# A change to a kernel

A Trainium2 kernel in raw Bass for eight cores. Each change is traced through the code before it is run; then its result is given, and at the end why.

## The inputs

From the reference program:

~~~python
D_MODEL = 1024
BATCH = 1
SEQ = 512
DEPTH = 1
MLA_HEADS = 8
MLA_NOPE = 64
MLA_ROPE = 32
MLA_V = 64
Q_LORA = 384
KV_LORA = 256
ROPE_THETA = 10000.0
MLA_QK = MLA_NOPE + MLA_ROPE
MLA_WIDTH = MLA_HEADS * MLA_V
DIL_HEADS = 8
DIL_HEAD_DIM = 64
DIL_PATTERNS = ((128, 1), (512, 4), (2048, 16))
DIL_WIDTH = DIL_HEADS * DIL_HEAD_DIM
BLOCK = 128
N_BRANCH = 2
D_FF = 4 * D_MODEL
LN_EPS = 1e-5
RMS_EPS = 1e-6
NEG = -1e30
ALPHA = (2 * DEPTH) ** 0.25
BETA = (8 * DEPTH) ** -0.25
SPLITS = (Q_LORA,
          Q_LORA + KV_LORA,
          Q_LORA + KV_LORA + MLA_ROPE,
          Q_LORA + KV_LORA + MLA_ROPE + 3 * DIL_WIDTH)
IN_WIDTH = Q_LORA + KV_LORA + MLA_ROPE + 3 * DIL_WIDTH + N_BRANCH * D_MODEL
kernel_name = 'hybrid_mla_dilated_gated_deepnorm'
_drawn_inputs = setup_inputs
def setup_inputs(seed: int = 0) -> dict:
    key = jax.random.key(seed)
    ks = jax.random.split(key, 20)
    f32 = jnp.float32
    def nrm(k, shape, fan_in, scale=1.0):
        return jax.random.normal(k, shape, f32) * (fan_in ** -0.5) * scale
    def gain(k, shape):
        return 1.0 + 0.02 * jax.random.normal(k, shape, f32)
    def small(k, shape):
        return 0.02 * jax.random.normal(k, shape, f32)
    L_ = DEPTH
    return {
        'x': jax.random.normal(ks[0], (BATCH, SEQ, D_MODEL), f32),
        'w_in': nrm(ks[1], (L_, D_MODEL, IN_WIDTH), D_MODEL),
        'b_gate': small(ks[2], (L_, N_BRANCH, D_MODEL)),
        'g_q_a': gain(ks[3], (L_, Q_LORA)),
        'w_uq': nrm(ks[4], (L_, Q_LORA, MLA_HEADS * MLA_QK), Q_LORA),
        'g_kv_a': gain(ks[5], (L_, KV_LORA)),
        'w_ukv': nrm(ks[6], (L_, KV_LORA, MLA_HEADS * (MLA_NOPE + MLA_V)), KV_LORA),
        'w_o_mla': nrm(ks[7], (L_, MLA_WIDTH, D_MODEL), MLA_WIDTH, BETA),
        'w_o_dil': nrm(ks[8], (L_, DIL_WIDTH, D_MODEL), DIL_WIDTH, BETA),
        'w_out': nrm(ks[9], (L_, D_MODEL, D_MODEL), D_MODEL, BETA),
        'ln1_g': gain(ks[10], (L_, D_MODEL)),
        'ln1_b': small(ks[11], (L_, D_MODEL)),
        'w_ff1': nrm(ks[12], (L_, D_MODEL, D_FF), D_MODEL, BETA),
        'w_ff2': nrm(ks[13], (L_, D_FF, D_MODEL), D_FF, BETA),
        'ln2_g': gain(ks[14], (L_, D_MODEL)),
        'ln2_b': small(ks[15], (L_, D_MODEL)),
    }
def setup_inputs(seed=0):
    import zlib
    import numpy as np
    out = dict(_drawn_inputs(seed))
    spreads = {}
    factors = {'b_gate': 8.0,
     'g_q_a': 8.0,
     'w_uq': 2.756,
     'g_kv_a': 8.0,
     'ln1_g': 8.055,
     'ln1_b': 7.835,
     'ln2_g': 8.24,
     'ln2_b': 8.232}
    for name, (base, spread) in spreads.items():
        noise = np.random.default_rng([zlib.crc32(name.encode()), seed]).standard_normal(out[name].shape)
        drawn = base * np.exp(spread * noise) if base else spread * noise
        out[name] = __import__('jax').numpy.asarray(drawn.astype(out[name].dtype))
    for name, factor in factors.items():
        out[name] = (out[name] * factor).astype(out[name].dtype)
    return out
~~~

## The kernel

This version passes the check below. Parts that the changes do not touch are left out, as marked.

~~~python
from contextlib import ExitStack
import numpy as np
import concourse.bass as bass
from concourse import mybir
F32 = mybir.dt.float32
F32R = mybir.dt.float32r
ALU = mybir.AluOpType
ACT = mybir.ActivationFunctionType
AX = mybir.AxisListType
P = 128
D, S, DFF = 1024, 512, 4096
NCORES = 8
OWN = S // NCORES
RANGE = 2 * OWN
KD, KF = D // P, DFF // P
NT = S // P
DKEYS = 384
ND = DKEYS // P
HEADS, NOPE, ROPE, VD = 8, 64, 32, 64
QK, HALF = NOPE + ROPE, ROPE // 2
PAIRS = HEADS // 2
QL, KVL = 384, 256
NQL, NKVL = QL // P, KVL // P
KVR = KVL + ROPE
DW = HEADS * 64
# ... lines 26 to 28 left out
NEG = -1e30
ALPHA = 2.0 ** 0.25
MLA_SCALE, DIL_SCALE = QK ** -0.5, 64 ** -0.5
SLOPES = [2.0 ** (-8.0 * (i + 1) / HEADS) for i in range(HEADS)]
PATTERNS = ((128, 1), (512, 4), (2048, 16))
FB = 1024
NFB = DFF // FB
FT = FB // P
WIDTHS = [("ident", P), ("fold", OWN), ("average", P), ("difference", P), ("dist", DKEYS), ("count", DKEYS), ("slope", PAIRS),
          ("cos_k", NT * HALF), ("sin_k", NT * HALF), ("cos_q", HALF), ("sin_q", HALF)]
AT, _at = {}, 0
# ... lines 40 to 44 left out
COL_GQ, COL_GKV, COL_BG = 0, NQL, NQL + NKVL
# ... lines 46 to 58 left out
""".split()]
UNITS = ([("lora", k) for k in range(KD)] + [("dv", i) for i in range(KD // 2)] + [("dqk", k) for k in range(KD - 2)]
         + [("uq", k) for k in range(NQL)] + [("dqk", k) for k in range(KD - 2, KD)] + [u for u in MIDDLE if u[0] in ("z", "ukv", "o")]
# ... lines 62 to 80 stand in the diff
ORDER += _units("lora", 0, KD) + [("lora_end", 0)]
ORDER += _units("dv", 0, 1) + [("lora_norm", 0)] + _units("dv", 1, KD // 2) + [("dv_end", 0)]
ORDER += _units("dqk", 0, 2) + [("kv_t", 0)] + _units("dqk", 2, 4) + [("qa_t", 0)] + _units("dqk", 4, 6)
ORDER += _units("uq", 0, NQL) + [("uq_end", 0)] + _units("dqk", 6, KD) + [("dqk_end", 0)]
ORDER += [("unit", UN[_u]) if _u in UN else _u for _u in MIDDLE] + _units("out", 0, KD) + [("norm", 0), ("norm_end", 0)]
for _b in range(NFB):
    ORDER += _units("ff1", _b * KD, _b * KD + 4)
    if _b:
        ORDER += [("hidden", _b - 1)]
# ... lines 90 to 120 stand in the diff
    own = list(range(base + parity, base + RANGE, 2))
    near = [t for t in range(base - RANGE, base + RANGE) if t >= 0 and t not in own]
    far = [t for t in range(0, max(base - RANGE, 0)) if t % 2 == parity]
    first = own + near + far
    assert len(first) <= DKEYS
    return np.array(first + [t for t in range(S) if t not in first])
def constants(core):
# ... lines 128 to 130 left out
    t[:, AT["fold"]] = np.tile(np.eye(OWN), (2, 1))
    rows = np.tile(order[:OWN], 2)[:, None]
# ... lines 133 to 145 left out
    own = np.tile(ang[:OWN], (2, 1))
# ... lines 147 to 149 left out
def causal_mask(core):
    order = tokens_of(core)
    return np.where(order[None, :] <= np.tile(order[:OWN], 2)[:, None], 0.0, NEG).astype(np.float32)
def layer_kernel(nc, a, out):
    st, early = ExitStack(), ExitStack()
    with st:
        def sb(name, shape, dt=F32, stack=st):
            return stack.enter_context(nc.sbuf_tensor(name, shape, dt))
# ... lines 158 to 166 stand in the diff
        cst_l = sb("constants", [P, LASTING])
        identr = sb("identity_rounded", [P, P], F32R)
# ... lines 169 to 174 stand in the diff
        qat = sb("q_a_t", [P, NQL, 2, OWN], F32R, early)
        vd = sb("dil_values", [P, ND, 2, DW], F32R, early)
# ... lines 177 to 181 left out
        qr3 = sb("q_rotary_t", [3 * ROPE, HEADS * OWN], F32R, early)
        qbm = sb("mla_queries_t", [P, PAIRS, 2, P], F32R, early)
# ... lines 184 to 205 stand in the diff
        mv = sb("mean_variance_of_halves", [P, 2, 2])
        mvd = sb("mean_variance_difference", [P, 2, 4])
        std = sb("deviation", [P, 2, 3])
        bank = [st.enter_context(nc.psum_tensor(f"bank{n}", [P, 512], F32)) for n in range(8)]
        def const(name):
            at = AT[name]
            return cst_l[:, at] if at.stop <= LASTING else cst_a[:, at.start - LASTING:at.stop - LASTING]
        ident, fold = const("ident"), const("fold")
# ... lines 214 to 229 left out
        raw_in = [sem(f"raw_in{n}") for n in range(NRAW + NLATE)]
        cst_in, cols_in, rows_in, mask_in = sem("cst_in"), sem("cols_in"), [sem(f"rows_in{n}") for n in range(2)], sem("mask_in")
        w_high, w_high_vector, w_low, w_low_pool, unit_done = (sem(n) for n in ("w_high", "w_high_vector", "w_low", "w_low_pool", "unit_done"))
        eps_set, zero_set = sem("eps_set"), sem("zero_set")
        qa_half, qa_sum, qa_sq, qa_dev, qa_normed = sem("qa_half"), sem("qa_sum"), sem("qa_sq"), sem("qa_dev"), sem("qa_normed")
        kv_read, kv_dev, kv_normed, k_rot = sem("kv_read"), sem("kv_dev"), sem("kv_normed"), sem("k_rot")
        dv_high, dv_low, dq_read, dk_high, dk_low = sem("dv_high"), sem("dv_low"), sem("dq_read"), sem("dk_high"), sem("dk_low")
        kvt_ps, kvt_high, kvt_low = sem("kvt_ps"), sem("kvt_high"), sem("kvt_low")
        qat_ps, qat_high, qat_low = sem("qat_ps"), sem("qat_high"), sem("qat_low")
        uq_read, q_rot, dqt_ps, dqt_high, dqt_low = sem("uq_read"), sem("q_rot"), sem("dqt_ps"), sem("dqt_high"), sem("dqt_low")
        qt_ps, qt_high, qt_low = sem("qt_ps"), sem("qt_high"), sem("qt_low")
# ... lines 241 to 253 stand in the diff
        def load(u):
            kind, n = u
            rows = slice(n * P, (n + 1) * P)
# ... lines 257 to 270 left out
                j = n % PAIRS
                return [(0, a[("w_o_dil", "w_o_mla")[n // PAIRS]][0][j * P:(j + 1) * P, :])]
# ... lines 273 to 289 stand in the diff
            RAW_COUNT[u] = _count[SLOT[n]]
        def raw_place(u):
# ... lines 292 to 298 stand in the diff
        def parts(u):
            src = raw_place(u)
# ... lines 301 to 315 stand in the diff
                    sp.wait_ge(pv_ps, PAIRS)
                elif SLOT[n] - NRAW in AFTER_LAST:
                    sp.wait_ge(sc_ps, 2 * PAIRS)
                for first, src in load(u):
                    sp.dma_start(raw_place(u)[:, first:first + src.shape[1]], src).then_inc(raw_in[SLOT[n]], 16)
                if n == SLOT.index(NRAW + AFTER_VALUES.start):
                    sp.wait_ge(pv_ps, PAIRS)
# ... lines 323 to 329 stand in the diff
                    sp.dma_start(cst_a[:, :], a["const"][:, LASTING:CONST_W]).then_inc(cst_in, 16)
                    sp.dma_start(cols[:, :], a["cols"]).then_inc(cols_in, 16)
            sp.wait_ge(rows_set, 2)
            sp.dma_start(out[:, 0:S], rows[0:OWN, 1, :]).then_inc(out_done, 16)
            sp.wait_ge(out_done, 32)
        @block.gpsimd
# ... lines 336 to 344 stand in the diff
            for q in (qbd, qbm):
                nc.gpsimd.memset(q[:, :, :, :].rearrange("p j s n -> p (j s n)").bitcast(F32), 0.0).then_inc(zero_set, 1)
            pool.dma_start(maskr[:, :], a["mask"]).then_inc(mask_in, 16)
            pool.dma_start(identr[:, :], a["const"][:, AT["ident"]]).then_inc(mask_in, 16)
            def dilated_bias(j):
# ... lines 350 to 354 left out
                nc.gpsimd.tensor_scalar(bias[:, j % 2, :], const("dist"), const("slope")[:, j:j + 1], None, ALU.mult).then_inc(pchain, 1)
                pool.wait_ge(pchain, j + 1)
                nc.gpsimd.tensor_tensor(bias[:, j % 2, :], bias[:, j % 2, :], const("count"), ALU.add).then_inc(bias_set, 1)
            def residual():
                pool.wait_ge(rows_in[0], 16 * 5)
# ... lines 360 to 366 stand in the diff
                elif kind == "max" and n + 2 < PAIRS:
# ... lines 368 to 371 left out
        def _(act):
            copy = ACT.Copy
# ... lines 374 to 381 stand in the diff
                ins.then_inc(w_high, 1)
            def done(kind, n):
                act.wait_ge(unit_done, UN[(kind, n)] + 1)
# ... lines 385 to 449 left out
            def exp(g):
# ... lines 451 to 454 left out
                src, factor = (prob[:, n, 0:w], 1.0) if g < PAIRS else (bank[n][:, :], MLA_SCALE)
                nc.scalar.activation(prob[:, n, 0:w], src, ACT.Exp, bias=nm[:, n:n + 1], scale=factor,
                                     accum_out=rs[:, n:n + 1]).then_inc(exp_set, 1)
            def p_split(g):
                w = DKEYS if g < PAIRS else S
                act.wait_ge(pt_ps, g + 1)
                if g >= 2:
                    act.wait_ge(pv_ps, g - 1)
                nc.scalar.activation(pt(g)[:, 0, 0:w], bank[2 + g % 2][:, 0:w], copy).then_inc(pt_high, 1)
            def pv_out(g):
# ... lines 465 to 496 stand in the diff
            def ff1_end(b):
# ... lines 498 to 515 stand in the diff
                    lora_norm()
# ... lines 517 to 538 left out
                elif kind == "pv_out":
                    pv_out(n)
                elif kind == "z_end":
# ... lines 542 to 549 stand in the diff
                    ff1_end(n)
                elif kind == "hidden":
                    hidden(n)
        @block.vector
        def _(dve):
            links = [0]
            def link(ins):
                links[0] += 1
                ins.then_inc(dchain, 1)
                dve.wait_ge(dchain, links[0])
            def low(dst, src, high, signal):
                nc.vector.tensor_tensor(dst, src, high.bitcast(F32), ALU.subtract).then_inc(signal, 1)
            def prep(u):
# ... lines 563 to 572 stand in the diff
                low(lo[:, cl:], src[:, cl:], high[:, cl:], w_low)
# ... lines 574 to 640 left out
            def maximum(g):
                n, w = g % 2, DKEYS if g < PAIRS else S
                dve.wait_ge(sc_ps, g + 1)
                if g < PAIRS:
# ... lines 645 to 649 left out
                    src = prob[:, n, 0:w]
# ... lines 651 to 653 left out
                else:
                    src = bank[n][:, :]
# ... lines 656 to 659 left out
            def scale(g):
                n, w = g % 2, DKEYS if g < PAIRS else S
                dve.wait_ge(exp_set, g + 1)
                link(nc.vector.reciprocal(rr[:, n:n + 1], rs[:, n:n + 1]))
                nc.vector.tensor_scalar(prob[:, n, 0:w], prob[:, n, 0:w], rr[:, n:n + 1], None, ALU.mult).then_inc(p_set, 1)
            def p_split(g):
# ... lines 666 to 676 stand in the diff
                if e < 2:
                    dve.wait_ge(cols_in, 16)
                    b_gate = cols[:, COL_BG + e * KD:COL_BG + (e + 1) * KD].unsqueeze(2).broadcast_to([P, KD, OWN])
                    nc.vector.tensor_tensor(zt[:, e, :].rearrange("p (k n) -> p k n", k=KD), ps.rearrange("p (k n) -> p k n", k=KD),
                                            b_gate, ALU.add).then_inc(zt_read, 1)
                elif e == 2:
                    dve.wait_ge(gate_set, 2)
                    nc.vector.tensor_tensor(mb[:, :], ps, zt[:, 1, :], ALU.mult).then_inc(zt_read, 1)
                else:
                    for c in range(2):
                        cs = slice(c * S // 2, (c + 1) * S // 2)
# ... lines 688 to 713 stand in the diff
                buf = rows[:, n, :]
                dve.wait_ge(stat_ps, n + 1)
# ... lines 716 to 721 left out
                dve.wait_ge(dev_set, n + 1)
                link(nc.vector.reciprocal(std[:, n, 2:3], std[:, n, 1:2]))
# ... lines 724 to 748 stand in the diff
                    lora_norm()
# ... lines 750 to 767 left out
                elif kind == "scale":
# ... lines 769 to 778 stand in the diff
                    norm(n)
                elif kind == "norm_end":
# ... lines 781 to 794 stand in the diff
                return ins
            def three(out_, stationary, moving, first, last):
# ... lines 797 to 799 left out
            def lora(k, slot):
# ... lines 801 to 806 left out
            def dv(i, slot):
# ... lines 808 to 813 left out
            def dqk(k, slot):
# ... lines 815 to 822 left out
            def uq(k, slot):
                if k == 0:
                    pe.wait_ge(kvt_low, NKVL + 1)
                    pe.wait_ge(qat_low, NQL)
                for b, cs in ((6, slice(0, HEADS * NOPE)), (7, slice(HEADS * NOPE, HEADS * QK))):
# ... lines 828 to 886 stand in the diff
                pe.wait_ge(kv_normed, NT)
# ... lines 888 to 918 left out
            def latent(i):
# ... lines 920 to 922 left out
                if j == 0:
                    split(("ukv", n))
                if i < 3:
# ... lines 926 to 932 stand in the diff
                    else:
                        stationary, moving = lambda s: kvt[:, k, s, j * P:(j + 1) * P], lambda m: ring[:, slot, m, k * DW:(k + 1) * DW]
                    ins = three(bank[UKV_BANK[i]][:, :], stationary, moving, k == 0, k == NKVL - 1)
                ins.then_inc(unit_done if j == PAIRS - 1 else ukv_ps, 1)
# ... lines 937 to 967 left out
            def pv(g):
# ... lines 969 to 975 stand in the diff
                j, v, tiles = g % PAIRS, (vd, vm)[g // PAIRS], (ND, NT)[g // PAIRS]
                for t in range(tiles):
# ... lines 978 to 980 left out
            def z_t(e):
                if e == 0:
                    pe.wait_ge(qt_low, 3)
                else:
                    pe.wait_ge(zt_read, e)
# ... lines 986 to 1028 stand in the diff
                    unit(n)
                elif kind == "kv_t":
# ... lines 1031 to 1054 left out
def kernel(**inputs):
# ... lines 1056 to 1059 left out
    w_ukv = np.asarray(inputs["w_ukv"]).reshape(1, KVL, HEADS, NOPE + VD)
    shared["w_ukv"] = np.concatenate([w_ukv[..., :NOPE].reshape(1, KVL, DW), w_ukv[..., NOPE:].reshape(1, KVL, DW)], axis=2)
# ... lines 1062 to 1068 stand in the diff
        own = dict(shared, x_t=np.ascontiguousarray(x[order].T), mask=causal_mask(core), const=constants(core),
                   x_own=np.concatenate([x[order[:OWN], :S], x[order[:OWN], S:]]))
# ... lines 1071 to 1078 left out
~~~

## The check

Each version is built for the chip and then run in the instruction-level simulator with its race detector on. The run must end, and the outputs must be finite and agree with the reference within bounds. A version can fail by a data race, a semaphore race, a deadlock, NaN or inf, wrong values, a read of memory that it has not written, or a refusal by the build. The simulator fills memory that was never written with NaN and refuses most reads of bytes that still belong to an earlier tile.

## Change 1, to the kernel above

~~~diff
--- before.py
+++ after.py
@@ -62,19 +62,28 @@
          + [("out", k) for k in range(KD)] + [("ff1", i) for i in range(NFB * KD)] + [("ff2", k) for k in range(KF)])
 UN = {u: n for n, u in enumerate(UNITS)}
 UNIT_W = {"lora": C_DQ, "uq": HEADS * QK}
-NRING = 6
+RINGED = ("lora", "dv", "dqk", "uq", "ukv")
+RING_UNITS = [u for u in UNITS if u[0] in RINGED]
+RN = {u: n for n, u in enumerate(RING_UNITS)}
+NRING = 5
 LAG = 1
-NORM_FIRST = 2
-NRAW, NLATE = 9, 10
-LOADS = []
+NRAW, NLATE = 11, 20
+LOADS, SPLITS = [], []
 for _n, _u in enumerate(UNITS):
     if _n < KD:
         LOADS.append(("x", _n))
+        SPLITS.append(("x", _n))
     LOADS.append(_u)
+    if _u in RN:
+        SPLITS.append(_u)
 LN = {u: n for n, u in enumerate(LOADS)}
+SN = {u: n for n, u in enumerate(SPLITS)}
 AHEAD = NRING - LAG
 UKV_BANK = [2, 3, 4, 2, 3, 4, 2, 3]
-POOL_LOW, POOL_LOW_FF2, VECTOR_HIGH = 0.38, 0.345, 96
+POOL_LOW, VECTOR_HIGH = 0.38, 96
+def place_of(tile):
+    return (tile % (KD // 2)) * 2 + tile // (KD // 2)
+BY_PLACE = sorted(range(KD), key=place_of)
 ORDER = []
 def _units(kind, lo, hi):
     return [("unit", UN[(kind, n)]) for n in range(lo, hi)]
@@ -90,31 +99,27 @@
     ORDER += _units("ff1", _b * KD + 4, (_b + 1) * KD) + [("ff1_end", _b)]
 ORDER += _units("ff2", 0, 4) + [("hidden", NFB - 1)] + _units("ff2", 4, KF) + [("norm", 1), ("norm_end", 1)]
 _steps, ORDER, _split = ORDER, [], 0
-def _split_to(unit):
+def _split_to(n):
     global _split, ORDER
-    end = LN[UNITS[min(unit, len(UNITS) - 1)]] + 1
+    end = SN[RING_UNITS[min(n, len(RING_UNITS) - 1)]] + 1
     ORDER += [("split", n) for n in range(_split, end)]
     _split = max(_split, end)
 _split_to(AHEAD - 1)
-_at = 0
 for _step in _steps:
-    if _step == ("z_t", 3):
-        _split_to(_at + NRING)
     ORDER.append(_step)
-    if _step[0] == "unit":
-        _at = _step[1]
-        if _at not in range(UN[("out", KD - NORM_FIRST)], UN[("out", KD - 1)] + 1):
-            _split_to(_at + AHEAD)
-    elif _step == ("norm", 0):
-        _split_to(_at + AHEAD - NORM_FIRST + 1)
-    elif _step == ("norm_end", 0):
-        _split_to(_at + NRING)
-AFTER_SCORES, AFTER_VALUES, AFTER_LAST = range(0, 5), range(5, 6), range(6, NLATE)
+    if _step[0] == "unit" and UNITS[_step[1]] in RN:
+        _split_to(RN[UNITS[_step[1]]] + AHEAD)
+AFTER_RING, AFTER_SCORES, AFTER_VALUES, AFTER_LAST = range(0, 10), range(10, 15), range(15, 16), range(16, NLATE)
 SLOT, BEFORE = list(range(NRAW)), [None] * NRAW
 for _kind, _n in ORDER:
-    _late = {("max", PAIRS - 1): AFTER_SCORES, ("pv_out", PAIRS - 1): AFTER_VALUES, ("max", 2 * PAIRS - 1): AFTER_LAST}.get((_kind, _n), ())
-    SLOT += [NRAW + _s for _s in _late] + ([SLOT[_n]] if _kind == "split" else [])
-    BEFORE += [None for _s in _late] + ([_n] if _kind == "split" else [])
+    _late = {("latent", 2 * PAIRS - 1): AFTER_RING, ("max", PAIRS - 1): AFTER_SCORES, ("pv_out", PAIRS - 1): AFTER_VALUES,
+             ("max", 2 * PAIRS - 1): AFTER_LAST}.get((_kind, _n), ())
+    SLOT += [NRAW + _s for _s in _late]
+    BEFORE += [None for _s in _late]
+    _left = SPLITS[_n] if _kind == "split" else UNITS[_n] if _kind == "unit" and UNITS[_n] not in RN else None
+    if _left is not None:
+        SLOT.append(SLOT[LN[_left]])
+        BEFORE.append(_left)
 def tokens_of(core):
     r, parity = divmod(core, 2)
     base = RANGE * r
@@ -158,9 +163,9 @@
         def sem(name):
             return st.enter_context(nc.semaphore(name))
         raw = sb("raw_loads", [P, NRAW, FB])
-        ring = sb("weight_parts", [P, NRING, 2, FB], F32R)
-        xs = sb("x_own", [P, KD, 2, OWN], F32R)
-        ot = sb("attention_out_t", [P, 2 * PAIRS, 2, OWN], F32R)
+        xs = sb("x_own_parts", [P, KD, 2, OWN], F32R)
+        xo = sb("x_own", [P, KD, OWN])
+        ot = sb("attention_out_t", [P, 2 * PAIRS, OWN])
         zraw = sb("projection_halves", [P, 2, FB])
         zt = sb("gates_t", [P, 2, KD * OWN])
         mb = sb("mixed_b", [P, KD * OWN])
@@ -169,6 +174,7 @@
         maskr = sb("causal_mask_rounded", [P, S], F32R)
         cols = sb("columns", [P, COLS_W])
         eps = sb("eps", [P, 2])
+        ring = sb("weight_parts", [P, NRING, 2, FB], F32R, early)
         kd = sb("dil_keys_t", [P, PAIRS, 2, DKEYS], F32R, early)
         qbd = sb("dil_queries_t", [P, PAIRS, 2, P], F32R, early)
         qa = sb("q_a_then_bias", [P, 2, QL], F32, early)
@@ -184,22 +190,20 @@
         cst_a = sb("attention_constants", [P, CONST_W - LASTING], F32, early)
         stat = sb("row_statistics", [P, 32], F32, early)
         early.close()
-        late = sb("late_raw_loads", [P, AFTER_SCORES.stop * FB])
-        sb("gap", [P, (PAIRS * 2 * (DKEYS + P) + 2 * QL + NQL * 2 * OWN) - AFTER_SCORES.stop * FB])
+        late_r = sb("late_raw_loads_of_ring", [P, len(AFTER_RING) * FB])
+        late = sb("late_raw_loads", [P, len(AFTER_SCORES) * FB])
+        sb("gap", [P, (PAIRS * 2 * (DKEYS + P) + 2 * QL + NQL * 2 * OWN) - len(AFTER_SCORES) * FB])
         late_v = sb("late_raw_loads_of_values", [P, len(AFTER_VALUES) * FB])
         res = sb("residual", [P, S])
         lng1 = sb("ln1_gain", [P, S])
         lnb1 = sb("ln1_bias", [P, S])
         lng2 = sb("ln2_gain", [P, S])
         late_k = sb("late_raw_loads_of_keys", [P, len(AFTER_LAST) * FB])
-        ff = sb("hidden_t", [P, KF, 2, OWN], F32R)
-        mixt = sb("mixed_t", [P, KD, 2, OWN], F32R)
-        ht = sb("h_t", [P, KD, 2, OWN], F32R)
+        ff = sb("hidden_t", [P, KF, OWN])
+        mixt = sb("mixed_t", [P, KD * OWN])
+        ht = sb("h_t", [P, KD * OWN])
         ma = sb("mixed_a", [P, KD * OWN])
-        relu = sb("relu", [P, 2, FT * OWN])
-        fsq = sb("relu_squared", [P, 2, FT * OWN])
         rows = sb("rows", [P, 2, S])
-        half = sb("other_half", [P, 2, S])
         hres = sb("h_residual", [P, S])
         lnb2 = sb("ln2_bias", [P, S])
         bns = sb("bn_statistics", [P, 2, 6])
@@ -241,13 +245,12 @@
         ukv_ps, ukv_high, ukv_low = sem("ukv_ps"), sem("ukv_high"), sem("ukv_low")
         bias_set, sc_ps, sc_read, max_set, exp_set, p_set = (sem(n) for n in ("bias_set", "sc_ps", "sc_read", "max_set", "exp_set", "p_set"))
         pt_ps, pt_high, pt_low = sem("pt_ps"), sem("pt_high"), sem("pt_low")
-        pv_ps, o_high, o_low = sem("pv_ps"), sem("o_high"), sem("o_low")
-        z_read, z_read_dve, zt_ps, zt_read, gate_set = sem("z_read"), sem("z_read_dve"), sem("zt_ps"), sem("zt_read"), sem("gate_set")
-        mix_set, mix_high, mix_low = sem("mix_set"), sem("mix_high"), sem("mix_low")
-        half_set, res_set, res_read, stat_set, stat_ps, var_set, dev_set = (
-            sem(n) for n in ("half_set", "res_set", "res_read", "stat_set", "stat_ps", "var_set", "dev_set"))
-        rows_set, ht_ps, ht_high, ht_low = sem("rows_set"), sem("ht_ps"), sem("ht_high"), sem("ht_low")
-        f_read, f_read_dve, f_ps, relu_set, f_sq, f_high, f_low = (sem(n) for n in ("f_read", "f_read_dve", "f_ps", "relu_set", "f_sq", "f_high", "f_low"))
+        pv_ps, o_set = sem("pv_ps"), sem("o_set")
+        z_read, zt_ps, zt_read, gate_set, mix_set = sem("z_read"), sem("zt_ps"), sem("zt_read"), sem("gate_set"), sem("mix_set")
+        res_set, res_read, stat_set, stat_ps, var_set, dev_set = (
+            sem(n) for n in ("res_set", "res_read", "stat_set", "stat_ps", "var_set", "dev_set"))
+        rows_set, ht_ps, ht_first, ht_second = sem("rows_set"), sem("ht_ps"), sem("ht_first"), sem("ht_second")
+        f_read, f_ps, f_set = sem("f_read"), sem("f_ps"), sem("f_set")
         out_done = sem("out_done")
         dchain, pchain = sem("vector_chain"), sem("pool_chain")
         w_in = a["w_in"][0]
@@ -273,17 +276,18 @@
             if kind == "ff1":
                 b, k = divmod(n, KD)
                 return [(0, a["w_ff1"][0][k * P:(k + 1) * P, b * FB:(b + 1) * FB])]
-            name = {"uq": "w_uq", "out": "w_out", "ff2": "w_ff2"}[kind]
+            if kind == "out":
+                k = BY_PLACE[n]
+                return [(0, a["w_out"][0][k * P:(k + 1) * P, :])]
+            name = {"uq": "w_uq", "ff2": "w_ff2"}[kind]
             return [(0, a[name][0][rows, :])]
         def row_vectors(queue, n, gain, shift):
             for c in range(2):
                 b, cs = slice(c * OWN, (c + 1) * OWN), slice(c * S, (c + 1) * S)
                 queue.dma_start(gain[b, :], a[f"ln{n}_g"][:, cs].broadcast_to([OWN, S])).then_inc(rows_in[n - 1], 16)
                 queue.dma_start(shift[b, :], a[f"ln{n}_b"][:, cs].broadcast_to([OWN, S])).then_inc(rows_in[n - 1], 16)
-        def h_tiles(s):
-            return ht[:, :, s, :].rearrange("p (c k) n -> p k c n", c=2)
-        def mixed(buf, c):
-            return buf[:, c * S // 2:(c + 1) * S // 2].rearrange("p (k n) -> p k n", k=KD // 2)
+        def own_tile(buf, tile):
+            return buf[:, place_of(tile) * OWN:(place_of(tile) + 1) * OWN]
         RAW_COUNT, _count = {}, [0] * (NRAW + NLATE)
         for n, u in enumerate(LOADS):
             _count[SLOT[n]] += 16 * len(load(u))
@@ -292,7 +296,7 @@
             slot = SLOT[LN[u]]
             if slot < NRAW:
                 return raw[:, slot, :]
-            for places, buf in ((AFTER_SCORES, late), (AFTER_VALUES, late_v), (AFTER_LAST, late_k)):
+            for places, buf in ((AFTER_RING, late_r), (AFTER_SCORES, late), (AFTER_VALUES, late_v), (AFTER_LAST, late_k)):
                 if slot - NRAW in places:
                     first = (slot - NRAW - places.start) * FB
                     return buf[:, first:first + FB]
@@ -301,15 +305,21 @@
             if u[0] == "x":
                 return src[:, 0:S], xt[:, u[1], 0, :], xt[:, u[1], 1, :], 0, P
             w = UNIT_W.get(u[0], FB)
-            r = UN[u] % NRING
-            return src[:, 0:w], ring[:, r, 0, 0:w], ring[:, r, 1, 0:w], VECTOR_HIGH, int(w * (POOL_LOW_FF2 if u[0] == "ff2" else POOL_LOW))
+            r = RN[u] % NRING
+            return src[:, 0:w], ring[:, r, 0, 0:w], ring[:, r, 1, 0:w], VECTOR_HIGH, int(w * POOL_LOW)
+        def before(u):
+            return UN[RING_UNITS[RN[u] - NRING]] + 1 if RN[u] >= NRING else None
         block = st.enter_context(nc.Block())
         @block.sync
         def _(sp):
             for n, u in enumerate(LOADS):
-                if BEFORE[n] is not None:
-                    sp.wait_ge(w_low, BEFORE[n] + 1)
-                    sp.wait_ge(w_low_pool, BEFORE[n] + 1)
+                if BEFORE[n] in SN:
+                    sp.wait_ge(w_low, SN[BEFORE[n]] + 1)
+                    sp.wait_ge(w_low_pool, SN[BEFORE[n]] + 1)
+                elif BEFORE[n] is not None:
+                    sp.wait_ge(unit_done, UN[BEFORE[n]] + 1)
+                elif SLOT[n] - NRAW in AFTER_RING:
+                    sp.wait_ge(unit_done, UN[("ukv", 1)] + 1)
                 elif SLOT[n] - NRAW in AFTER_SCORES:
                     sp.wait_ge(sc_read, PAIRS)
                 elif SLOT[n] - NRAW in AFTER_VALUES:
@@ -323,7 +333,7 @@
                     sp.dma_start(res[:, :], a["x_own"]).then_inc(rows_in[0], 16)
                     row_vectors(sp, 1, lng1, lnb1)
                 if u == ("ff1", 2 * KD):
-                    sp.wait_ge(o_low, 2 * 2 * PAIRS)
+                    sp.wait_ge(o_set, 2 * 2 * PAIRS)
                     row_vectors(sp, 2, lng2, lnb2)
                 if u == ("lora", KD - 1):
                     sp.dma_start(cst_l[:, :], a["const"][:, 0:LASTING]).then_inc(cst_in, 16)
@@ -336,9 +346,11 @@
         def _(pool):
             def prep(u):
                 src, high, lo, _, c = parts(u)
-                pool.wait_ge(w_high, LN[u] + 1)
-                if u[0] != "x":
-                    pool.wait_ge(w_high_vector, UN[u] + 1)
+                pool.wait_ge(w_high, SN[u] + 1)
+                if u[0] == "x":
+                    nc.gpsimd.tensor_copy(xo[:, u[1], :], src[:, 0:OWN])
+                else:
+                    pool.wait_ge(w_high_vector, RN[u] + 1)
                 nc.gpsimd.tensor_tensor(lo[:, 0:c], src[:, 0:c], high[:, 0:c].bitcast(F32), ALU.subtract).then_inc(w_low_pool, 1)
             nc.gpsimd.memset(eps[:, 0:1], RMS_EPS).then_inc(eps_set, 1)
             nc.gpsimd.memset(eps[:, 1:2], LN_EPS).then_inc(eps_set, 1)
@@ -360,7 +372,7 @@
                 nc.gpsimd.tensor_scalar(res[:, :], res[:, :], ALPHA, None, ALU.mult).then_inc(res_set, 1)
             for kind, n in ORDER:
                 if kind == "split":
-                    prep(LOADS[n])
+                    prep(SPLITS[n])
                 elif kind == "uq_end":
                     dilated_bias(0)
                     dilated_bias(1)
@@ -374,8 +386,8 @@
             def prep(u):
                 src, high, _, c, _ = parts(u)
                 act.wait_ge(raw_in[SLOT[LN[u]]], RAW_COUNT[u])
-                if u[0] != "x" and UN[u] >= NRING:
-                    act.wait_ge(unit_done, UN[u] - NRING + 1)
+                if u[0] != "x" and before(u):
+                    act.wait_ge(unit_done, before(u))
                 ins = nc.scalar.activation(high[:, c:], src[:, c:], copy)
                 if u[0] == "x":
                     ins = nc.scalar.activation(xs[:, u[1], 0, :], src[:, 0:OWN], copy)
@@ -465,32 +477,26 @@
                 act.wait_ge(pv_ps, g + 1)
                 for i in range(2):
                     b, o = slice(64 * i, 64 * i + 64), P * (g % 4) + 64 * i
-                    nc.scalar.activation(ot[b, g, 0, :], bank[4][b, o:o + OWN], copy).then_inc(o_high, 1)
+                    nc.scalar.activation(ot[b, g, :], bank[4][b, o:o + OWN], copy).then_inc(o_set, 1)
             def z_end(e):
                 done(("z", "z", "o", "o")[e], (KD - 1, 2 * KD - 1, PAIRS - 1, 2 * PAIRS - 1)[e])
                 if e >= 2:
                     act.wait_ge(zt_ps, e - 1)
-                for n in range(2 if e < 3 else 1):
-                    nc.scalar.activation(zraw[:, e % 2, n * 512:(n + 1) * 512], bank[6 + n][:, :], copy).then_inc(z_read, 1)
+                w = S if e < 3 else S // 2
+                for c in range(S // w):
+                    nc.scalar.activation(zraw[:, e % 2, c * w:(c + 1) * w], bank[6 + e % 2][:, c * w:(c + 1) * w], copy).then_inc(z_read, 1)
             def sigmoid(e):
                 act.wait_ge(zt_read, e + 1)
                 nc.scalar.activation(zt[:, e, :], zt[:, e, :], ACT.Sigmoid).then_inc(gate_set, 1)
             def z_t(e):
                 if e == 3:
                     nc.scalar.activation(std[:, 0, 0:1], eps[:, 1:2], ACT.Sqrt)
-                    for c in range(2):
-                        act.wait_ge(mix_set, c + 1)
-                        nc.scalar.activation(mixt[:, c * KD // 2:(c + 1) * KD // 2, 0, :], mixed(ma, c), copy).then_inc(mix_high, 1)
-            def norm(n):
-                done(*(("out", KD - 1), ("ff2", KF - 1))[n])
-                nc.scalar.activation(half[0:OWN, n, :], bank[2][OWN:P, :], copy).then_inc(half_set, 1)
-                nc.scalar.activation(half[OWN:P, n, :], bank[3][0:OWN, :], copy).then_inc(half_set, 1)
             def norm_end(n):
                 act.wait_ge(var_set, n + 1)
                 nc.scalar.activation(std[:, n, 1:2], std[:, n, 0:1], ACT.Sqrt, bias=eps[:, 1:2]).then_inc(dev_set, 1)
                 if n == 0:
                     act.wait_ge(ht_ps, 1)
-                    nc.scalar.activation(h_tiles(0), bank[4][:, :].rearrange("p (k c n) -> p k c n", k=KD // 2, c=2), copy).then_inc(ht_high, 1)
+                    nc.scalar.activation(ht[:, 0:S // 2], bank[4][:, 0:S // 2], copy).then_inc(ht_first, 1)
                 else:
                     act.wait_ge(rows_set, 2)
                     act.dma_start(out[:, S:D], rows[OWN:P, 1, :]).then_inc(out_done, 16)
@@ -498,18 +504,13 @@
                 done("ff1", (b + 1) * KD - 1)
                 if b >= 2:
                     act.wait_ge(f_ps, b - 1)
-                nc.scalar.activation(zraw[:, b % 2, 0:512], bank[(6, 0)[b % 2]][:, :], copy).then_inc(f_read, 1)
+                nc.scalar.activation(zraw[:, b % 2, 0:S], bank[6 + b % 2][:, :], ACT.Relu).then_inc(f_read, 1)
             def hidden(b):
                 act.wait_ge(f_ps, b + 1)
-                if b >= 2:
-                    act.wait_ge(f_sq, b - 1)
-                nc.scalar.activation(relu[:, b % 2, :], bank[5 - b % 2][:, :], ACT.Relu).then_inc(relu_set, 1)
-                act.wait_ge(relu_set, b + 1)
-                nc.scalar.activation(ff[:, b * FT:(b + 1) * FT, 0, :], relu[:, b % 2, :].rearrange("p (k n) -> p k n", k=FT),
-                                     ACT.Square).then_inc(f_high, 1)
+                nc.scalar.activation(ff[:, b * FT:(b + 1) * FT, :].rearrange("p k n -> p (k n)"), bank[5 - b % 2][:, :], ACT.Square).then_inc(f_set, 1)
             for kind, n in ORDER:
                 if kind == "split":
-                    prep(LOADS[n])
+                    prep(SPLITS[n])
                 elif kind == "lora_end":
                     lora_end()
                 elif kind == "lora_norm":
@@ -542,8 +543,6 @@
                     z_end(n)
                 elif kind == "z_t":
                     z_t(n)
-                elif kind == "norm":
-                    norm(n)
                 elif kind == "norm_end":
                     norm_end(n)
                 elif kind == "ff1_end":
@@ -563,10 +562,10 @@
                 src, high, lo, ch, cl = parts(u)
                 if u[0] != "x":
                     dve.wait_ge(raw_in[SLOT[LN[u]]], RAW_COUNT[u])
-                    if UN[u] >= NRING:
-                        dve.wait_ge(unit_done, UN[u] - NRING + 1)
+                    if before(u):
+                        dve.wait_ge(unit_done, before(u))
                     nc.vector.tensor_copy(high[:, 0:ch], src[:, 0:ch]).then_inc(w_high_vector, 1)
-                dve.wait_ge(w_high, LN[u] + 1)
+                dve.wait_ge(w_high, SN[u] + 1)
                 if u[0] == "x":
                     own = xs[:, u[1], :, :]
                     nc.vector.tensor_tensor(own[:, 1, :], src[:, 0:OWN], own[:, 0, :].bitcast(F32), ALU.subtract)
@@ -666,11 +665,6 @@
                 w = DKEYS if g < PAIRS else S
                 dve.wait_ge(pt_high, g + 1)
                 low(pt(g)[:, 1, 0:w], bank[2 + g % 2][:, 0:w], pt(g)[:, 0, 0:w], pt_low)
-            def pv_out(g):
-                for i in range(2):
-                    b, o = slice(64 * i, 64 * i + 64), P * (g % 4) + 64 * i
-                    dve.wait_ge(o_high, 2 * g + i + 1)
-                    low(ot[b, g, 1, :], bank[4][b, o:o + OWN], ot[b, g, 0, :], o_low)
             def z_t(e):
                 dve.wait_ge(zt_ps, e + 1)
                 ps = bank[5][:, :]
@@ -688,26 +682,13 @@
                         if c:
                             dve.wait_ge(zt_ps, 5)
                         link(nc.vector.tensor_tensor(ma[:, cs], bank[(5, 0)[c]][:, 0:S // 2], zt[:, 0, cs], ALU.mult))
-                        nc.vector.tensor_tensor(ma[:, cs], ma[:, cs], mb[:, cs], ALU.add).then_inc(mix_set, 1)
-                    for c in range(2):
-                        dve.wait_ge(mix_high, c + 1)
-                        tiles = mixt[:, c * KD // 2:(c + 1) * KD // 2, :, :]
-                        low(tiles[:, :, 1, :], mixed(ma, c), tiles[:, :, 0, :], mix_low)
-            def z_end(e):
-                if e == 3:
-                    dve.wait_ge(unit_done, UN[("o", 2 * PAIRS - 1)] + 1)
-                    dve.wait_ge(zt_ps, 2)
-                    nc.vector.tensor_copy(zraw[:, e % 2, 512:1024], bank[7][:, :]).then_inc(z_read_dve, 1)
+                        nc.vector.tensor_tensor(mixt[:, cs], ma[:, cs], mb[:, cs], ALU.add).then_inc(mix_set, 1)
             def norm(n):
                 buf = rows[:, n, :]
                 dve.wait_ge(unit_done, UN[(("out", KD - 1), ("ff2", KF - 1))[n]] + 1)
                 dve.wait_ge(res_set, n + 1)
-                for c in range(2):
-                    b = slice(c * OWN, (c + 1) * OWN)
-                    nc.vector.tensor_tensor(rows[b, n, :], bank[2 + c][b, :], (res, hres)[n][b, :], ALU.add).then_inc(res_read, 1)
-                dve.wait_ge(res_read, 2 * n + 2)
-                dve.wait_ge(half_set, 2 * n + 2)
-                link(nc.vector.tensor_tensor(buf, buf, half[:, n, :], ALU.add))
+                nc.vector.tensor_tensor(buf, bank[2][:, :], (res, hres)[n][:, :], ALU.add).then_inc(res_read, 1)
+                dve.wait_ge(res_read, n + 1)
                 link(nc.vector.bn_stats(bns[:, n, :], buf))
                 nc.vector.bn_aggr(mv[:, n, :], bns[:, n, :]).then_inc(stat_set, 1)
             def norm_end(n):
@@ -724,25 +705,14 @@
                 nc.vector.scalar_tensor_tensor(out=buf, in0=buf, scalar=std[:, n, 2:3], in1=(lnb1, lnb2)[n][:, :],
                                                op0=ALU.mult, op1=ALU.add).then_inc(rows_set, 1)
                 if n == 0:
-                    dve.wait_ge(ht_high, 1)
-                    low(h_tiles(1), bank[4][:, :].rearrange("p (k c n) -> p k c n", k=KD // 2, c=2), h_tiles(0), ht_low)
+                    dve.wait_ge(ht_ps, 2)
+                    nc.vector.tensor_copy(ht[:, S // 2:S], bank[3][:, 0:S // 2]).then_inc(ht_second, 1)
             def ff1_end(b):
-                dve.wait_ge(unit_done, UN[("ff1", (b + 1) * KD - 1)] + 1)
-                if b >= 2:
-                    dve.wait_ge(f_ps, b - 1)
-                nc.vector.tensor_copy(zraw[:, b % 2, 512:1024], bank[(6, 0)[b % 2] + 1][:, :]).then_inc(f_read_dve, 1)
                 if b == 0:
                     nc.vector.tensor_scalar(hres[:, :], rows[:, 0, :], ALPHA, None, ALU.mult).then_inc(res_set, 1)
-            def hidden(b):
-                dve.wait_ge(relu_set, b + 1)
-                nc.vector.tensor_tensor(fsq[:, b % 2, :], relu[:, b % 2, :], relu[:, b % 2, :], ALU.mult).then_inc(f_sq, 1)
-                dve.wait_ge(f_sq, b + 1)
-                dve.wait_ge(f_high, b + 1)
-                tiles = ff[:, b * FT:(b + 1) * FT, :, :]
-                low(tiles[:, :, 1, :], fsq[:, b % 2, :].rearrange("p (k n) -> p k n", k=FT), tiles[:, :, 0, :], f_low)
             for kind, n in ORDER:
                 if kind == "split":
-                    prep(LOADS[n])
+                    prep(SPLITS[n])
                 elif kind == "lora_end":
                     lora_end()
                 elif kind == "lora_norm":
@@ -769,10 +739,6 @@
                     scale(n)
                 elif kind == "p_split":
                     p_split(n)
-                elif kind == "pv_out":
-                    pv_out(n)
-                elif kind == "z_end":
-                    z_end(n)
                 elif kind == "z_t":
                     z_t(n)
                 elif kind == "norm":
@@ -781,14 +747,14 @@
                     norm_end(n)
                 elif kind == "ff1_end":
                     ff1_end(n)
-                elif kind == "hidden":
-                    hidden(n)
         @block.tensor
         def _(pe):
             PASSES = ((0, 0), (0, 1), (1, 0))
             def split(u):
-                pe.wait_ge(w_low, LN[u] + 1)
-                pe.wait_ge(w_low_pool, LN[u] + 1)
+                pe.wait_ge(w_low, SN[u] + 1)
+                pe.wait_ge(w_low_pool, SN[u] + 1)
+            def landed(u):
+                pe.wait_ge(raw_in[SLOT[LN[u]]], RAW_COUNT[u])
             def own(out_, stationary, slot, columns, first, last):
                 for s in range(2):
                     ins = nc.tensor.matmul(out_, stationary, ring[:, slot, s, columns], start=first and s == 0, stop=last and s == 1)
@@ -828,59 +794,55 @@
                     ins = own(bank[b][:, 0:cs.stop - cs.start], qat[:, k, :, :].rearrange("p s n -> p (s n)"), slot, cs,
                               k == 0, k == NQL - 1)
                 return ins
-            def rows_512(stationary, slot, banks, first, last):
-                for n in range(2):
-                    ins = own(bank[banks[n]][:, :], stationary.rearrange("p s n -> p (s n)"), slot, slice(n * 512, (n + 1) * 512), first, last)
+            def rows_1024(stationary, u, acc, first, last):
+                landed(u)
+                for c in range(2):
+                    ins = nc.tensor.matmul(acc[c * OWN:(c + 1) * OWN, :], stationary, raw_place(u)[:, c * S:(c + 1) * S], start=first, stop=last)
                 return ins
-            def z(n, slot):
+            def z(n, u):
+                b, k = divmod(n, KD)
+                if n == 0:
+                    pe.wait_ge(uq_read, 2)
+                return rows_1024(xo[:, k, :], u, bank[6 + b], k == 0, k == KD - 1)
+            def o(g, u):
+                b, j = divmod(g, PAIRS)
+                if j == 0:
+                    pe.wait_ge(z_read, b + 1)
+                pe.wait_ge(o_set, 2 * (g + 1))
+                return rows_1024(ot[:, g, :], u, bank[6 + b], j == 0, j == PAIRS - 1)
+            def out_proj(n, u):
+                if n == 0:
+                    pe.wait_ge(pt_low, 2 * PAIRS)
+                if n % (KD // 2) == 0:
+                    pe.wait_ge(mix_set, n // (KD // 2) + 1)
+                return rows_1024(own_tile(mixt, BY_PLACE[n]), u, bank[2], n == 0, n == KD - 1)
+            def ff1(n, u):
                 b, k = divmod(n, KD)
                 if k == 0:
                     if b == 0:
-                        pe.wait_ge(uq_read, 2)
-                    else:
-                        pe.wait_ge(z_read, 2)
-                return rows_512(xs[:, k, :, :], slot, (6, 7), k == 0, k == KD - 1)
-            def o(g, slot):
-                b, j = divmod(g, PAIRS)
-                if j == 0:
-                    pe.wait_ge(z_read, 2 * (b + 2))
-                pe.wait_ge(o_low, 2 * (g + 1))
-                return rows_512(ot[:, g, :, :], slot, (6, 7), j == 0, j == PAIRS - 1)
-            def out_proj(k, slot):
+                        pe.wait_ge(z_read, 5)
+                        pe.wait_ge(ht_first, 1)
+                        pe.wait_ge(ht_second, 1)
+                    elif b > 1:
+                        pe.wait_ge(f_read, b - 1)
+                return rows_1024(own_tile(ht, k), u, bank[6 + b % 2], k == 0, k == KD - 1)
+            def ff2(k, u):
                 if k == 0:
-                    pe.wait_ge(pt_low, 2 * PAIRS)
-                if k % (KD // 2) == 0:
-                    pe.wait_ge(mix_low, k // (KD // 2) + 1)
-                return rows_512(mixt[:, k, :, :], slot, (2, 3), k == 0, k == KD - 1)
-            def ff1(n, slot):
-                b, k = divmod(n, KD)
-                if k == 0:
-                    if b == 0:
-                        pe.wait_ge(z_read, 7)
-                        pe.wait_ge(z_read_dve, 1)
-                        pe.wait_ge(ht_low, 1)
-                    elif b == 1:
-                        pe.wait_ge(exp_set, 2 * PAIRS)
-                        pe.wait_ge(mix_set, 2)
-                    else:
-                        pe.wait_ge(f_read, b - 1)
-                        pe.wait_ge(f_read_dve, b - 1)
-                first = (6, 0)[b % 2]
-                return rows_512(ht[:, k, :, :], slot, (first, first + 1), k == 0, k == KD - 1)
-            def ff2(k, slot):
-                if k == 0:
-                    pe.wait_ge(res_read, 2)
-                    pe.wait_ge(half_set, 2)
+                    pe.wait_ge(res_read, 1)
                 if k % FT == 0:
-                    pe.wait_ge(f_low, k // FT + 1)
-                return rows_512(ff[:, k, :, :], slot, (2, 3), k == 0, k == KF - 1)
-            USE = {"lora": lora, "dv": dv, "dqk": dqk, "uq": uq, "z": z, "o": o, "out": out_proj, "ff1": ff1, "ff2": ff2}
+                    pe.wait_ge(f_set, k // FT + 1)
+                return rows_1024(ff[:, k // FT * FT + place_of(k % FT), :], u, bank[2], k == 0, k == KF - 1)
+            RINGED_USE = {"lora": lora, "dv": dv, "dqk": dqk, "uq": uq}
+            USE = {"z": z, "o": o, "out": out_proj, "ff1": ff1, "ff2": ff2}
             def unit(n):
                 kind, i = UNITS[n]
                 if kind == "ukv":
                     return
-                split((kind, i))
-                USE[kind](i, n % NRING).then_inc(unit_done, 1)
+                if kind in USE:
+                    USE[kind](i, (kind, i)).then_inc(unit_done, 1)
+                else:
+                    split((kind, i))
+                    RINGED_USE[kind](i, RN[(kind, i)] % NRING).then_inc(unit_done, 1)
             def kv_t():
                 pe.wait_ge(dv_low, ND)
                 pe.wait_ge(cst_in, 32)
@@ -926,7 +888,7 @@
                     pe.wait_ge(dk_low, i + 2)
                 else:
                     pe.wait_ge(ukv_low, i - 2)
-                slot = UN[("ukv", n)] % NRING
+                slot = RN[("ukv", n)] % NRING
                 for k in range(NKVL):
                     if n == 0:
                         stationary, moving = lambda s: ring[:, slot, s, k * DW + j * P:k * DW + (j + 1) * P], lambda m: kvt[:, k, m, :]
@@ -969,7 +931,7 @@
                 if g == 0:
                     pe.wait_ge(ukv_low, 6)
                 else:
-                    pe.wait_ge(o_low, 2 * g)
+                    pe.wait_ge(o_set, 2 * g)
                 if g == PAIRS:
                     pe.wait_ge(ukv_low, 2 * PAIRS)
                 pe.wait_ge(pt_low, g + 1)
@@ -986,43 +948,43 @@
                 if e == 3:
                     pe.wait_ge(exp_set, 2 * PAIRS - 1)
                     for c in range(2):
-                        pe.wait_ge(*((z_read, 7), (z_read_dve, 1))[c])
-                        for k in range(KD // 2):
-                            o = (c * KD // 2 + k) * P
-                            ins = nc.tensor.matmul(bank[(5, 0)[c]][:, k * OWN:(k + 1) * OWN], zraw[:, e % 2, o:o + P], fold, start=True, stop=True)
+                        pe.wait_ge(z_read, 4 + c)
+                        for k in range(2):
+                            o = (2 * c + k) * P
+                            ins = nc.tensor.transpose(bank[(5, 0)[c]][:, k * P:(k + 1) * P], zraw[:, e % 2, o:o + P], ident)
                         ins.then_inc(zt_ps, 1)
                     return
-                pe.wait_ge(z_read, 2 * (e + 1))
-                for k in range(KD):
-                    ins = nc.tensor.matmul(bank[5][:, k * OWN:(k + 1) * OWN], zraw[:, e % 2, k * P:(k + 1) * P], fold, start=True, stop=True)
+                pe.wait_ge(z_read, e + 1)
+                for k in range(KD // 2):
+                    ins = nc.tensor.transpose(bank[5][:, k * P:(k + 1) * P], zraw[:, e % 2, k * P:(k + 1) * P], ident)
                 ins.then_inc(zt_ps, 1)
             def norm(n):
                 if n == 0:
                     pe.wait_ge(mix_set, 1)
                 else:
-                    pe.wait_ge(relu_set, NFB)
+                    pe.wait_ge(f_set, NFB)
                 pe.wait_ge(stat_set, n + 1)
                 for c, name in enumerate(("average", "difference")):
                     ins = nc.tensor.matmul(bank[5][:, 2 * c:2 * c + 2], const(name), mv[:, n, :], start=True, stop=True)
                 ins.then_inc(stat_ps, 1)
             def norm_end(n):
                 if n == 0:
-                    pe.wait_ge(o_low, 2 * 2 * PAIRS)
+                    pe.wait_ge(o_set, 2 * 2 * PAIRS)
                     pe.wait_ge(rows_set, 1)
                     for k in range(KD // 2):
-                        ins = nc.tensor.transpose(bank[4][:, k * P:(k + 1) * P], rows[:, 0, k * P:(k + 1) * P], ident)
-                    ins.then_inc(ht_ps, 1)
+                        ins = nc.tensor.transpose(bank[4 - k // 2][:, k % 2 * P:(k % 2 + 1) * P], rows[:, 0, k * P:(k + 1) * P], ident)
+                        if k % 2:
+                            ins.then_inc(ht_ps, 1)
             def hidden(b):
                 if b == 0:
                     pe.wait_ge(var_set, 1)
                 elif b == 1:
-                    pe.wait_ge(ht_low, 1)
-                else:
-                    pe.wait_ge(relu_set, b - 1)
+                    pe.wait_ge(ht_first, 1)
+                else:
+                    pe.wait_ge(f_set, b - 1)
                 pe.wait_ge(f_read, b + 1)
-                pe.wait_ge(f_read_dve, b + 1)
-                for k in range(FT):
-                    ins = nc.tensor.matmul(bank[5 - b % 2][:, k * OWN:(k + 1) * OWN], zraw[:, b % 2, k * P:(k + 1) * P], fold, start=True, stop=True)
+                for k in range(KD // 2):
+                    ins = nc.tensor.transpose(bank[5 - b % 2][:, k * P:(k + 1) * P], zraw[:, b % 2, k * P:(k + 1) * P], ident)
                 ins.then_inc(f_ps, 1)
             for kind, n in ORDER:
                 if kind == "unit":
@@ -1062,7 +1024,7 @@
     w_uq = np.asarray(inputs["w_uq"]).reshape(1, QL, HEADS, QK)
     shared["w_uq"] = np.concatenate([w_uq[..., :NOPE].reshape(1, QL, HEADS * NOPE), w_uq[..., NOPE:].reshape(1, QL, HEADS * ROPE)], axis=2)
     shared["cols"] = np.concatenate([np.asarray(inputs["g_q_a"]).reshape(NQL, P), np.asarray(inputs["g_kv_a"]).reshape(NKVL, P),
-                                     np.asarray(inputs["b_gate"]).reshape(2 * KD, P)]).T.copy()
+                                     np.asarray(inputs["b_gate"]).reshape(2, KD, P)[:, BY_PLACE].reshape(2 * KD, P)]).T.copy()
     maps = []
     for core in range(NCORES):
         order = tokens_of(core)
~~~

### Trace

1. Hunks in order.
 - Header: `NRING` 6→5, `NRAW, NLATE` = 11, 20. New `RINGED`, `SPLITS`, `SN`, `RN`, `place_of`, `BY_PLACE`; `SLOT`/`BEFORE` are rebuilt and late slots freed by units are reused.
 - Buffers: `xo` is new; `ot`, `ff`, `mixt`, `ht` become single fp32; `ring` moves to `early`, with `late_r` over it; `relu`, `fsq`, `half` go.
 - Semaphores: `o_set`, `f_set`, `ht_first`, `ht_second` are new; `mix_high`, `half_set` and others go.
 - Loads: `out` rows follow `BY_PLACE`; the sync queue waits on `unit_done`.
 - Pool: copies x into `xo`.
 - ACT: `norm` goes; `z_end`, `z_t`, `norm_end`, `hidden` shrink; `ff1_end` applies ReLU in place of the copy.
 - DVE: `pv_out`, `z_end`, `hidden` go; `norm`, `norm_end`, `ff1_end` shrink.
 - PE: `rows_1024` reads raw fp32 loads; fold matmuls become transposes.
 - Host: `b_gate` is permuted.

2. Overlay. `ring` is the first `early` buffer: 5·2·1024 = 10240 words; `late_r` is 10·1024 = 10240. Then `kd`+`qbd`+`qa`+`qat` = 3072+1024+768+384 = 5248, against `late` 5120 plus a gap of 128. `late_v` 1024 plus four vectors of 512 = 3072 = `vd`. The first loads into `late_r` wait `unit_done >= UN[("ukv", 1)] + 1`, and `ukv` 1 is the last ring unit, so each ring reader has finished, provided PE finishes units in UNITS order; MIDDLE is left out.

3. Slots. Can a load wait for something behind it? A slot is appended when an earlier step frees one, and `SLOT[LN[_left]]` must already exist then. First trip: loads 0 to 10 take slots 0 to 10; load 11 waits for split 0. The `ukv` 0 split has 31 splits ahead of it, so 42 slots exist and it may have at most 10 z units before it. Their number lies in the omitted MIDDLE. The last late slots start after `max` 7, under `sp.wait_ge(sc_ps, 2 * PAIRS)`.

4. `xo`. Pool copies x, then issues the subtraction that raises `w_low_pool`. Each Q7 core takes its instructions in order, and the increment needs all cores, so it covers the copy too. PE passes `w_low_pool` in `split` before z starts.

5. `rows_1024`. The stationary operand is [128, 64] fp32, the moving one [128, 512] fp32, and the output is partitions 0–63 or 64–127 of one bank. Does the second `start` clear the first half's bits? The Trainium skill's PSUM page gives the zero region as one bank times the quadrants written; these halves use quadrants 0–1 and 2–3, so the groups are independent.

6. Layout. Transposing columns k·128.. puts feature c·512+k·128+p at column k·128+c·64, so place = 2k+c, which is `place_of`. `BY_PLACE` = 0,4,1,5,2,6,3,7. Tile 5 has place 3: `b_gate` column 3 is tile 5, `out` unit 3 loads rows of tile 5 and reads place 3 of `mixt`. ff2 at k=13 reads 8 + place_of(5) = 11. All agree. ReLU may move ahead of the transpose because the bank now holds the full sum.

7. Banks 6 and 7. z 0/1 use 6/7 after `uq_read` 2. o 0 waits `z_read` 1, o 1 waits `z_read` 2. ff1 block 0 waits `z_read` 5, which also covers bank 7 for block 1; block 2 waits `f_read` 1, block 3 `f_read` 2. `z_read` counts 1, 2, 3, then 4 and 5, matching `z_read, 4 + c`.

8. Banks 2 to 5 and 0. Out on bank 2 waits `pt_low` 8; ff2 waits `res_read` 1. `ht` transposes use bank 4 after `o_set` 16 and bank 3, whose last readers precede `pt_low` 8. hidden 0 on bank 5 waits `var_set`, hidden 1 on bank 4 waits `ht_first`, hidden 3 waits `f_set` 2. Bank 0 in `z_t(3)` waits `exp_set` 7, covering g = 6.

9. DVE neighbours. `ff1_end(0)` lost its `unit_done` wait, so is `rows` visible when `hres` is formed? Between them DVE waits `ht_ps` 2, and PE raises that after `rows_set` 1: ordered. `mb` is written at e = 2 and read at e = 3; PE's `z_t(3)` waits `zt_read` 3 before `zt_ps` 4, so that is ordered too. `hres` into norm 1 goes through `res_set` 2.

10. ACT's removed blocks and their waits. `z_t(3)` still issues `nc.scalar.activation(std[:, 0, 0:1], eps[:, 1:2], ACT.Sqrt)`, a table preload with no increment. Before, two `mix_high` increments followed it on ACT, and DVE waited `mix_high` before its norm; ACT's `norm` then gave `half_set`, which DVE waited for as well. Both are gone.

11. Who else touches `std[:, 0, 0:1]`? `norm_end(0)` on ACT waits `var_set` 1 and takes the square root of `std[:, n, 0:1]`, so that word is produced before `var_set`, in DVE's `norm_end`. The exact producing line is left out, but ACT's read after `var_set` fixes the word.

12. Does anything order ACT's preload write before DVE's variance write? ACT's last increments before the preload are `z_read` 4 and 5 in `z_end(3)`. That step must precede `z_t(3)` on ACT, because the old `z_t(3)` waited for `mix_set`, which itself needed `z_end(3)`. Following the chain: `z_read` 5 → `zt_ps` 5 → `mix_set` → out units → `unit_done` → DVE `norm(0)` → `stat_set` → `stat_ps` → DVE writes the variance. No link comes from ACT after the preload. Splits no longer exist there, since every ring unit is split by then, and ACT has no work in out units. Its next printed signal is `dev_set`, after `var_set`.

13. Could a hidden DVE wait close it? It would need an ACT increment between the preload and `dev_set`. pv_out, exp and the sigmoids all precede `z_end(3)` by data dependence, so none remains to supply one. The two writes to the same bytes are therefore unordered, however long the out projection makes the usual gap; elapsed time is not a semaphore.

14. Forecast. Layout, counts and banks hold where printed; the slot bound in step 3 rests on omitted lines. The fault found is a write against a write on `std[:, 0, 0:1]` between ACT and DVE, left bare by removing `mix_high` and `half_set`. It holds on every schedule as a missing order, so the race detector should report it, although the values would probably come out right.

Verdict before the run: it fails with a data race (chance of passing: 22 in 100).

### Result

The version failed with a data race.

~~~text
RaceCondition: Single-core race (core 0)
WRITE(deviation) without proper synchronization with prior op WRITE(deviation) which is Activation instruction #124, but this WRITE is only synchronized with Activation instructions through #123.
Prior Instruction I-733 : ACT Activation out=[dt.float32@deviation_set:[[6, 128], [1, 1]]] in=[dt.float32@eps_set+1:[[2, 128], [1, 1]], 0, 1, 0] func=ActivationFunctionType.Sqrt 
Current Instruction I-1115 : DVE TensorScalarPtr wait:S[vector_chain]>=24 out=[dt.float32@deviation_set:[[6, 128], [1, 1]]] in=[dt.float32@mean_variance_difference_set+2:[[8, 128], [1, 1]], dt.float32@mean_variance_difference_set+2:[[8, 128], [1, 1]], dt.float32@mean_variance_difference_set+1:[[8, 128], [1, 1]]] op0=AluOpType.mult reverse0=False op1=AluOpType.add reverse1=False apply_transpose=False is_tensor_scalar_addr=False is_scalar_tensor_tensor=True is_tensor_tensor_scan=False negate_second_output=False  update:S[var_set]++1
~~~

## Trying a fix

Steps 10 to 13 found it: Activation #124, I-733, is the `ACT.Sqrt` preload into `std[:, 0, 0:1]`; DVE I-1115 writes the same bytes, synchronized only through #123. A signal from the preload, awaited before that write, supplies the missing order.

~~~diff
--- before.py
+++ after.py
@@ -253,4 +253,5 @@
         f_read, f_ps, f_set = sem("f_read"), sem("f_ps"), sem("f_set")
         out_done = sem("out_done")
+        sqrt_loaded = sem("sqrt_loaded")
         dchain, pchain = sem("vector_chain"), sem("pool_chain")
         w_in = a["w_in"][0]
@@ -491,5 +492,5 @@
             def z_t(e):
                 if e == 3:
-                    nc.scalar.activation(std[:, 0, 0:1], eps[:, 1:2], ACT.Sqrt)
+                    nc.scalar.activation(std[:, 0, 0:1], eps[:, 1:2], ACT.Sqrt).then_inc(sqrt_loaded, 1)
             def norm_end(n):
                 act.wait_ge(var_set, n + 1)
@@ -688,4 +689,5 @@
                 dve.wait_ge(unit_done, UN[(("out", KD - 1), ("ff2", KF - 1))[n]] + 1)
                 dve.wait_ge(res_set, n + 1)
+                dve.wait_ge(sqrt_loaded, 1)
                 nc.vector.tensor_tensor(buf, bank[2][:, :], (res, hres)[n][:, :], ALU.add).then_inc(res_read, 1)
                 dve.wait_ge(res_read, n + 1)
~~~

DVE waits for the preload's only increment in `norm(0)`, before `norm_end(0)` writes the variance. ACT reaches the preload in `z_t(3)` without needing `norm(0)`, so no wait cycle forms. One semaphore is added and no buffer moves. The printed waits on `zraw`, `hres` and banks 2 to 7 hold on recount. The remaining risk is a later fault in the feed-forward part that this race hid, or wrong values resting on left-out lines. Chance of passing: 86 in 100.

The patched version passed the check.

The run confirms that one increment from the preload and one DVE wait cure the race and that it hid no second fault that the check can find; it was not run on a chip. The wait stands in `norm`, before the row sum rather than before the variance write, so that sum may no longer overlap the preload; in `norm(1)` it is already met. One semaphore is spent, and the change stays whole.

## Why change 1 failed

The rule, which the race detector's message applies here, is that writes by two engines to the same bytes need a semaphore path from the first to the second. Before the change, `mix_high` from ACT's two copies after the preload, and later `half_set` from ACT's `norm`, supplied that path, because DVE waited for both before its variance work.

On a chip the long chain probably lets the preload land first, but nothing guarantees it; a late one would replace the variance with a constant. Harm there is unclear (not run).

The trace in hindsight. The forecast was right. Step 12 decided it: no signal leaves ACT between the preload and DVE's variance write.

Step 13 is false in part: "pv_out, exp and the sigmoids all precede `z_end(3)` by data dependence". That follows for pv_out and exp, through `o_set` and the o units. It does not for the sigmoids: they wait `zt_read` 1 and 2, while `z_end(3)` waits the o units and `zt_ps` 2 and never `gate_set`, so the printed waits leave them unordered with it. For the same reason step 12 could not know that `z_read` 4 and 5 were ACT's last increments before the preload. The conclusion of step 13 stands all the same. Before the change ACT's `z_t(3)` waited for `mix_set`, which DVE raises only after its `z_t(2)` has waited for `gate_set` 2, so in the unchanged order of steps both sigmoids come before the preload.

Steps 2, 3 and 11 leaned on left-out lines; the pass of the patched version answers the slot doubt of step 3 for the build and simulator.

To carry over. When removing an engine's work from a kernel, list the signals that went with it and check whether any earlier read or write on that engine that gives no signal of its own, such as the write of an activation-table preload, relied on them to be ordered before another engine's conflicting access to the same bytes.
